# Re-ordering of the per-tile HGRN2 recurrence across the scalar, vector and tensor engines in the projection pass

A Trainium2 kernel in raw Bass, reviewed for correctness before it was run.

## The reference

~~~python
import math
import jax, jax.numpy as jnp
from jax import lax
import numpy as np
D_MODEL = 1024
BATCH = 1
SEQ = 2048
DEPTH = 1
DEC_BATCH = 8
DEC_SEQ = 8
PAST_LEN = 512
PAGE_SIZE = 128
D_ATTN = D_MODEL // 2
D_HGRN = D_MODEL - D_ATTN
D_MIX = D_ATTN + D_HGRN
A_HEADS = 4
A_DV = D_ATTN // A_HEADS
A_DQK = A_DV // 2
ROT_DIM = A_DQK // 4
ROPE_THETA = 500000.0
H_HEADS = 4
H_DK = D_HGRN // H_HEADS
H_DV = D_HGRN // H_HEADS
HGRN_CHUNK = 64
Q_BLOCK = 128
EPS = 1e-6
kernel_name = "hymba_diffattn_hgrn2_step"
def _split_points():
    sizes = [A_HEADS * 2 * A_DQK, A_HEADS * 2 * A_DQK, A_HEADS * A_DV, D_ATTN,
             H_HEADS * H_DK, H_HEADS * H_DK, H_HEADS * H_DV, D_HGRN]
    return [int(c) for c in np.cumsum(sizes)[:-1]]
def _rms_norm(x, g):
    xf = x.astype(jnp.float32)
    y = xf * lax.rsqrt(jnp.mean(xf * xf, axis=-1, keepdims=True) + EPS)
    return (y * g.astype(jnp.float32)).astype(x.dtype)
def _rope(x, pos):
    inv = ROPE_THETA ** (-jnp.arange(0, ROT_DIM, 2, dtype=jnp.float32) / ROT_DIM)
    ang = pos.astype(jnp.float32)[:, None] * inv[None, :]
    cos = jnp.cos(ang)[None, :, None, None, :]
    sin = jnp.sin(ang)[None, :, None, None, :]
    xf = x.astype(jnp.float32)
    half = ROT_DIM // 2
    x1, x2 = xf[..., :half], xf[..., half:ROT_DIM]
    out = jnp.concatenate([x1 * cos - x2 * sin, x2 * cos + x1 * sin, xf[..., ROT_DIM:]], axis=-1)
    return out.astype(x.dtype)
def _mixer_inputs(x, pos, norm_g, w_in, q_norm_g, k_norm_g, lb):
    B, T, _ = x.shape
    h = _rms_norm(x, norm_g)
    aq, ak, av, ag, hq, hf, hi, hg = jnp.split(h @ w_in, _split_points(), axis=-1)
    aq = _rope(_rms_norm(aq.reshape(B, T, A_HEADS, 2, A_DQK), q_norm_g), pos)
    ak = _rope(_rms_norm(ak.reshape(B, T, A_HEADS, 2, A_DQK), k_norm_g), pos)
    av = av.reshape(B, T, A_HEADS, A_DV)
    hq = jax.nn.silu(hq).reshape(B, T, H_HEADS, H_DK)
    f = lb + (1.0 - lb) * jax.nn.sigmoid(hf.astype(jnp.float32))
    logf = jnp.log(f).reshape(B, T, H_HEADS, H_DK)
    hk = (1.0 - f).reshape(B, T, H_HEADS, H_DK)
    hi = hi.reshape(B, T, H_HEADS, H_DV)
    return aq, ak, av, ag, hq, hk, logf, hi, hg
def _diff_attend(q, k, v, q_pos, k_pos, lam):
    s = jnp.einsum('bqhmd,bshmd->bhmqs', q.astype(jnp.float32), k.astype(jnp.float32)) * (A_DQK ** -0.5)
    mask = k_pos[None, :] <= q_pos[:, None]
    s = jnp.where(mask, s, -jnp.inf)
    p = jax.nn.softmax(s, axis=-1)
    w = p[:, :, 0] - lam * p[:, :, 1]
    return jnp.einsum('bhqs,bshd->bqhd', w, v.astype(jnp.float32))
def _prompt_attend(q, k, v, pos, lam):
    B, T = q.shape[:2]
    nb = T // Q_BLOCK
    qb = q.reshape(B, nb, Q_BLOCK, A_HEADS, 2, A_DQK).swapaxes(0, 1)
    pb = pos.reshape(nb, Q_BLOCK)
    o = lax.map(lambda a: _diff_attend(a[0], k, v, a[1], pos, lam), (qb, pb))
    return o.swapaxes(0, 1).reshape(B, T, A_HEADS, A_DV)
def _hgrn2(q, k, logf, v, S0):
    B, T, H, DK = q.shape
    DV = v.shape[-1]
    C = HGRN_CHUNK if T % HGRN_CHUNK == 0 else T
    n = T // C
    def to_chunks(a):
        return a.astype(jnp.float32).reshape(B, n, C, H, a.shape[-1]).swapaxes(0, 1)
    xs = (to_chunks(q), to_chunks(k), to_chunks(logf), to_chunks(v))
    tri = jnp.tril(jnp.ones((C, C), dtype=bool))[None, :, :, None, None]
    def step(S, inp):
        qc, kc, lfc, vc = inp
        b = jnp.cumsum(lfc, axis=1)
        diff = b[:, :, None] - b[:, None, :]
        decay = jnp.exp(jnp.where(tri, diff, -jnp.inf))
        att = jnp.einsum('bthd,bshd,btshd->bhts', qc, kc, decay)
        o = jnp.einsum('bhts,bshv->bthv', att, vc) + jnp.einsum('bthd,bhdv->bthv', qc * jnp.exp(b), S)
        bC = b[:, -1]
        S_new = jnp.exp(bC)[..., None] * S + jnp.einsum('bshd,bshv->bhdv', kc * jnp.exp(bC[:, None] - b), vc)
        return S_new, o
    S_fin, o = lax.scan(step, S0.astype(jnp.float32), xs)
    return o.swapaxes(0, 1).reshape(B, T, H, DV), S_fin
def _merge(x, o_attn, ag, o_hgrn, hg, subln_g, hgrn_norm_g, lam_init, w_out):
    B, T, _ = x.shape
    a = (_rms_norm(o_attn, subln_g) * (1.0 - lam_init)).reshape(B, T, D_ATTN) * jax.nn.silu(ag.astype(jnp.float32))
    r = _rms_norm(o_hgrn, hgrn_norm_g).reshape(B, T, D_HGRN) * jax.nn.silu(hg.astype(jnp.float32))
    mix = jnp.concatenate([a, r], axis=-1).astype(x.dtype)
    return x + mix @ w_out
def setup_inputs(seed: int = 0) -> dict:
    key = jax.random.key(seed)
    ks = jax.random.split(key, 20)
    n_pages = PAST_LEN // PAGE_SIZE
    n_used = DEC_BATCH * n_pages
    n_pool = n_used + max(1, n_used // 4)
    f32 = jnp.float32
    d_in = 2 * A_HEADS * 2 * A_DQK + A_HEADS * A_DV + D_ATTN + 2 * H_HEADS * H_DK + H_HEADS * H_DV + D_HGRN
    page_table = jax.random.permutation(ks[5], n_pool)[:n_used].reshape(DEC_BATCH, n_pages).astype(jnp.int32)
    return {
        "x_prompt": jax.random.normal(ks[0], (BATCH, SEQ, D_MODEL), f32),
        "x_sample": jax.random.normal(ks[1], (DEC_BATCH, DEC_SEQ, D_MODEL), f32),
        "cache_k": jax.random.normal(ks[2], (DEPTH, n_pool, PAGE_SIZE, A_HEADS, 2 * A_DQK), f32),
        "cache_v": jax.random.normal(ks[3], (DEPTH, n_pool, PAGE_SIZE, A_HEADS, A_DV), f32),
        "state_hgrn": 0.5 * jax.random.normal(ks[4], (DEPTH, DEC_BATCH, H_HEADS, H_DK, H_DV), f32),
        "page_table": page_table,
        "norm_g": 1.0 + 0.02 * jax.random.normal(ks[6], (DEPTH, D_MODEL), f32),
        "w_in": jax.random.normal(ks[7], (DEPTH, D_MODEL, d_in), f32) * D_MODEL ** -0.5,
        "q_norm_g": 1.0 + 0.02 * jax.random.normal(ks[8], (DEPTH, A_DQK), f32),
        "k_norm_g": 1.0 + 0.02 * jax.random.normal(ks[9], (DEPTH, A_DQK), f32),
        "lambda_q1": 0.1 * jax.random.normal(ks[10], (DEPTH, A_DQK), f32),
        "lambda_k1": 0.1 * jax.random.normal(ks[11], (DEPTH, A_DQK), f32),
        "lambda_q2": 0.1 * jax.random.normal(ks[12], (DEPTH, A_DQK), f32),
        "lambda_k2": 0.1 * jax.random.normal(ks[13], (DEPTH, A_DQK), f32),
        "subln_g": 1.0 + 0.02 * jax.random.normal(ks[14], (DEPTH, A_DV), f32),
        "hgrn_lb_logits": 0.1 * jax.random.normal(ks[15], (DEPTH + 1, H_HEADS * H_DK), f32),
        "hgrn_norm_g": 1.0 + 0.02 * jax.random.normal(ks[16], (DEPTH, H_DV), f32),
        "w_out": jax.random.normal(ks[17], (DEPTH, D_MIX, D_MODEL), f32) * D_MIX ** -0.5,
    }
def reference(x_prompt, x_sample, cache_k, cache_v, state_hgrn, page_table, norm_g, w_in, q_norm_g,
              k_norm_g, lambda_q1, lambda_k1, lambda_q2, lambda_k2, subln_g, hgrn_lb_logits,
              hgrn_norm_g, w_out):
    Bp, Tp, _ = x_prompt.shape
    Bs, Ts, _ = x_sample.shape
    past_len = page_table.shape[1] * cache_k.shape[2]
    pos_p = jnp.arange(Tp, dtype=jnp.int32)
    pos_s = past_len + jnp.arange(Ts, dtype=jnp.int32)
    kpos_s = jnp.arange(past_len + Ts, dtype=jnp.int32)
    lb_all = jnp.cumsum(jax.nn.softmax(hgrn_lb_logits.astype(jnp.float32), axis=0), axis=0)
    xp, xs = x_prompt, x_sample
    nk_p, nv_p, ns_p, nk_s, nv_s, ns_s = [], [], [], [], [], []
    for l in range(DEPTH):
        lam_init = 0.8 - 0.6 * math.exp(-0.3 * l)
        lam = (jnp.exp(jnp.sum(lambda_q1[l].astype(jnp.float32) * lambda_k1[l].astype(jnp.float32)))
               - jnp.exp(jnp.sum(lambda_q2[l].astype(jnp.float32) * lambda_k2[l].astype(jnp.float32)))
               + lam_init)
        lb = lb_all[l]
        aq, ak, av, ag, hq, hk, lf, hi, hg = _mixer_inputs(xp, pos_p, norm_g[l], w_in[l], q_norm_g[l], k_norm_g[l], lb)
        o_a = _prompt_attend(aq, ak, av, pos_p, lam)
        S0 = jnp.zeros((Bp, H_HEADS, H_DK, H_DV), jnp.float32)
        o_h, S_p = _hgrn2(hq, hk, lf, hi, S0)
        xp = _merge(xp, o_a, ag, o_h, hg, subln_g[l], hgrn_norm_g[l], lam_init, w_out[l])
        nk_p.append(ak.reshape(Bp, Tp, A_HEADS, 2 * A_DQK))
        nv_p.append(av)
        ns_p.append(S_p)
        saq, sak, sav, sag, shq, shk, slf, shi, shg = _mixer_inputs(xs, pos_s, norm_g[l], w_in[l], q_norm_g[l], k_norm_g[l], lb)
        pk = cache_k[l][page_table].reshape(Bs, past_len, A_HEADS, 2, A_DQK)
        pv = cache_v[l][page_table].reshape(Bs, past_len, A_HEADS, A_DV)
        k_all = jnp.concatenate([pk, sak.astype(pk.dtype)], axis=1)
        v_all = jnp.concatenate([pv, sav.astype(pv.dtype)], axis=1)
        so_a = _diff_attend(saq, k_all, v_all, pos_s, kpos_s, lam)
        so_h, S_s = _hgrn2(shq, shk, slf, shi, state_hgrn[l])
        xs = _merge(xs, so_a, sag, so_h, shg, subln_g[l], hgrn_norm_g[l], lam_init, w_out[l])
        nk_s.append(sak.reshape(Bs, Ts, A_HEADS, 2 * A_DQK))
        nv_s.append(sav)
        ns_s.append(S_s)
    return (xp, xs, jnp.stack(nk_p), jnp.stack(nv_p), jnp.stack(ns_p),
            jnp.stack(nk_s), jnp.stack(nv_s), jnp.stack(ns_s))
_drawn_inputs = setup_inputs
def setup_inputs(seed=0):
    import zlib
    import numpy as np
    out = dict(_drawn_inputs(seed))
    spreads = {}
    factors = {'q_norm_g': 8.0,
     'lambda_q1': 200.0,
     'lambda_q2': 59.648,
     'subln_g': 138.518,
     'hgrn_norm_g': 103.83,
     'lambda_k2': 8.0}
    for name, (base, spread) in spreads.items():
        noise = np.random.default_rng([zlib.crc32(name.encode()), seed]).standard_normal(out[name].shape)
        drawn = base * np.exp(spread * noise) if base else spread * noise
        out[name] = __import__('jax').numpy.asarray(drawn.astype(out[name].dtype))
    for name, factor in factors.items():
        out[name] = (out[name] * factor).astype(out[name].dtype)
    return out
~~~

## The kernel before

This version passed the check below.

Parts that the change does not touch are left out, as marked.

~~~python
from contextlib import ExitStack
import numpy as np
import concourse.bass as bass
from concourse import mybir
ALU = mybir.AluOpType
ACT = mybir.ActivationFunctionType
AX = mybir.AxisListType
F32 = mybir.dt.float32
F32R = mybir.dt.float32r
BF16 = mybir.dt.bfloat16
I32 = mybir.dt.int32
P = 128
D = 1024
KD = D // P
SEQ, DEC_B, DEC_T = 2048, 8, 8
NS = DEC_B * DEC_T
NP = SEQ // P
NT = NP + 1
GW = 512
NG = 8
H = 4
DQ = 64
DV = 128
HALF = 8
PAST, PAGE = 512, 128
NPG = PAST // PAGE
N_POOL = 40
EPS = 1e-6
LAM_INIT = 0.2
SCALE = DQ ** -0.5
# ... lines 31 to 49 left out
PIECES = 4
PB = KD // PIECES
# ... lines 52 to 71 left out
BLOCKS = (128, 64, 32, 16, 8, 4)
NL = len(BLOCKS) + 1
LEAF_Q, LEAF_QE, LEAF_K, LEAF_KD = 6, 7, 8, 9
SLOTS = 10
F_MIN = 2.0 ** -62
def level_views(ap, width):
# ... lines 78 to 80 left out
    return v[:, :, 0, :], v[:, :, 1, :], ref
def decay_differences(dve, b, lv, blocks, last, n0=0):
    for slot, width in blocks:
        b_lo, b_up, ref = level_views(b, width)
# ... lines 85 to 94 left out
    return dve.tensor_tensor(lv[:, LEAF_KD - n0, :].rearrange("p (n w) -> p n w", w=last), end, run, ALU.subtract)
def decay_products(pool, lv, q, k, blocks, n0=0):
    for slot, width in blocks:
        e_lo, e_up, _ = level_views(lv[:, slot - n0, :], width)
# ... lines 99 to 107 left out
LAST = NT - 1
EVICT = list(range(NP - 1)) + [LAST, NP - 1]
def pass_projections(nc, io, keep):
    with ExitStack() as ctx:
        def sb(name, shape, dt=F32):
            return ctx.enter_context(nc.sbuf_tensor("h_" + name, shape, dt))
        def sem(name):
            return ctx.enter_context(nc.semaphore("h_" + name))
# ... lines 116 to 154 left out
        psum = ctx.enter_context(nc.psum_tensor("h_banks", [P, 8, GW], F32))
# ... lines 156 to 172 left out
        place = {t: n for n, t in enumerate(EVICT)}
        def half(ap, hf):
            return ap[:, hf * 2 * P:(hf + 1) * 2 * P]
        def col(t):
            return rstd[:, t:t + 1]
        @block.sync
        def _(sp):
# ... lines 180 to 196 left out
            def again(t):
# ... lines 198 to 205 left out
                sp.dma_start(f32(x_lo[t % 2][:, :, :]).rearrange("p k t -> p (k t)"), io["xl_s"][t]).then_inc(s["x2_load"][t % 2], 16)
            def out_rows(t, name):
                return io[name + "_p"][t * P:(t + 1) * P, :] if t < NP else io[name + "_s"][:, :]
            def store_qk(t):
                n, rows = place[t], P if t < NP else NS
                sp.wait_ge(s["qk_rot"], n + 1)
                sp.dma_start(io["q_s"][t * P:t * P + rows, :], qk[0:rows, t % 2, 0:8].rearrange("p a b -> p (a b)")).then_inc(s["store_q"][t % 2], 16)
                sp.dma_start(out_rows(t, "k"), qk[0:rows, t % 2, 8:16].rearrange("p a b -> p (a b)")).then_inc(s["store_q"][t % 2], 16)
            def store_v(t):
                rows = P if t < NP else NS
                sp.wait_ge(s["v_ready"], place[t] + 1)
                sp.dma_start(out_rows(t, "v"), vb[0:rows]).then_inc(s["store_v"], 16)
            def store_g(t):
                rows = P if t < NP else NS
# ... lines 220 to 289 left out
            def store(t):
                sp.wait_ge(s["o_out"], t + 1)
                sp.dma_start(io["mr_s"][t * P:(t + 1) * P, :], o_out).then_inc(s["store"], 16)
            for t in range(2, NT):
                again(t)
# ... lines 295 to 317 left out
        def _(pool):
            def scale_x(t):
                pool.wait_ge(s["xs_load"][t % 2], 16 * (t // 2 + 1))
                pool.tensor_tensor(xs[t % 2], xs[t % 2], wg[:, :, None].broadcast_to([P, KD, P]), ALU.mult).then_inc(s["x_scaled"], 1)
            def rotate(t):
                n, q = place[t], qk[:, t % 2]
                pool.wait_ge(s["qk_norm"], 2 * n + 2)
                pool.tensor_tensor(q.rearrange("p (a h) d -> p a h d", a=2), q.rearrange("p (a h) d -> p a h d", a=2),
                                   qkg[:, :, None, :].broadcast_to([P, 2, 8, DQ]), ALU.mult).then_inc(s["qk_g"], 1)
                pool.wait_ge(s["qk_g"], n + 1)
                tile = rope[:, t:t + 1, :]
# ... lines 329 to 335 left out
                pool.wait_ge(s["qk_t2"], 2 * n + 2)
                pool.tensor_tensor(q[:, :, 0:2 * HALF], rot[:, 0], rot[:, 1], ALU.add).then_inc(s["qk_rot"], 1)
            pool.wait_ge(s["consts"], 16)
            scale_x(0)
# ... lines 340 to 352 left out
            def operands(i):
                for hf in range(2):
                    pool.wait_ge(s["decay"], 2 * i + hf + 1)
                    pool.wait_ge(s["qT"], i + 1)
                    pool.wait_ge(s["f_clamped"], i + 1)
                    decay_products(pool, lv[hf], half(qT, hf), half(kT, hf), all_levels).then_inc(s["operands"], 1)
            def gated(t, pt):
                pool.wait_ge(s["o_norm"], t + 1)
                o3 = o_out.rearrange("p (h v) -> p h v", h=H)
                pool.tensor_tensor(o3, o3, ng[:, None, :].broadcast_to([P, H, DV]), ALU.mult).then_inc(s["o_g"], 1)
                pool.wait_ge(s["o_g"], t + 1)
                pool.wait_ge(s["gate"], t + 1)
                pool.tensor_tensor(o_out, o_out, gate[:, pt], ALU.mult).then_inc(s["o_out"], 1)
            operands(0)
            for t in range(NP - 1):
# ... lines 368 to 371 left out
        def _(act):
# ... lines 373 to 465 left out
            gate_out(NP - 1)
            def gate_input(i, p):
                act.wait_ge(s["proj"][7], i + 1)
                after(act, s["o_out"], i - 1)
                act.activation(gate[:, p], bank[1], ACT.Silu, scale=col(i)).then_inc(s["gate"], 1)
            def inputs_q(i):
                act.wait_ge(s["proj"][4], i + 1)
                after(act, s["qT_ps"], i)
                act.activation(q_tok, bank[0], ACT.Silu, scale=col(i)).then_inc(s["q_tok"], 1)
            def inputs_f(i):
                act.wait_ge(s["proj"][5], i + 1)
                after(act, s["sT_ps"], i)
                act.activation(s_tok, bank[1], ACT.Sigmoid, scale=col(i)).then_inc(s["s_tok"], 1)
            def q_columns(i):
                act.wait_ge(s["qT_ps"], i + 1)
                after(act, s["operands"], 2 * i)
                act.activation(qT, tps.rearrange("p h t -> p (h t)"), ACT.Copy).then_inc(s["qT"], 1)
            def value_input(i, p):
                act.wait_ge(s["proj"][6], i + 1)
                act.activation(v_tok[:, p], bank[0], ACT.Copy, scale=col(i)).then_inc(s["v_tok"], 1)
            def decays(i):
                act.wait_ge(s["f_clamped"], i + 1)
                act.activation(lfT, lfT, ACT.Ln).then_inc(s["log_f"], 1)
            def exps(i, hf):
                act.wait_ge(s["diff"], 2 * i + hf + 1)
                act.activation(lv[hf], lv[hf], ACT.Exp).then_inc(s["decay"], 1)
            def tile_decay(p):
                act.activation(ebc[:, p], bT.rearrange("p (h t) -> p h t", h=H)[:, :, P - 1], ACT.Exp).then_inc(s["ebc"], 1)
            def o_stats(t):
                act.wait_ge(s["av"], 4 * t + 4)
                after(act, s["store"], 16 * t)
                act.activation(o_out, ops.rearrange("p h v -> p (h v)"), ACT.Square).then_inc(s["o_sq"], 1)
                act.wait_ge(s["o_ss"], t + 1)
                act.activation(oss[:, 1], oss[:, 0], ACT.Sqrt, bias=eps[:, 0:1], scale=1.0 / DV).then_inc(s["o_root"], 1)
            def step(t, pt, more):
                i, p = t + 1, 1 - pt
                gate_input(t, pt)
                inputs_q(i)
                inputs_f(i)
                act.wait_ge(s["kdT_ps"], t + 1)
                after(act, s["gain_ps"], t)
                act.activation(kd_tok, kps.rearrange("p h d -> p (h d)"), ACT.Copy).then_inc(s["kd_tok"], 1)
                q_columns(i)
                decays(i)
                if more:
                    exps(i, 0)
                value_input(i, p)
                if more:
                    exps(i, 1)
                    tile_decay(p)
                o_stats(t)
            act.wait_ge(s["x_lo"], NT)
            inputs_q(0)
            pieces(7)
            inputs_f(0)
            act.wait_ge(s["store_q"][0], 32 * 9)
            act.wait_ge(s["store_q"][1], 32 * 8)
            q_columns(0)
            decays(0)
            exps(0, 0)
            value_input(0, 0)
            exps(0, 1)
            tile_decay(0)
            act.wait_ge(s["store_v"], 16 * NT)
            act.wait_ge(s["store_g"], 16 * NT)
            for t in range(NP):
                step(t, t % 2, t < NP - 1)
            gate_input(NP, 0)
        @block.vector
        def _(dve):
            def piece(n):
                b, g = n % PIECES, n // PIECES
                dve.wait_ge(s["w_hi"], n + 1)
                ks = slice(b * PB, (b + 1) * PB)
                dve.tensor_tensor(w_lo[g % 4][:, ks, :], stage[b], f32(w_hi[g % 4][:, ks, :]), ALU.subtract).then_inc(s["w_lo"], 1)
            def pieces(g):
                for n in range(g * PIECES, (g + 1) * PIECES):
                    piece(n)
            def split_x(t):
                dve.wait_ge(s["x_hi"], t + 1)
                dve.tensor_tensor(x_lo[t % 2][:, :, :], xs[t % 2], f32(x_hi[t % 2][:, :, :]), ALU.subtract).then_inc(s["x_lo"], 1)
            def scale_of_x(t):
                dve.wait_ge(s["x_root"], t + 1)
                dve.reciprocal(col(t), ssx[:, 2 + t % 2:3 + t % 2]).then_inc(s["x_rs"], 1)
            def sums_qk(t):
                n = place[t]
                for g in range(2):
                    dve.wait_ge(s["qk_sq"], 2 * n + g + 1)
                    dve.tensor_reduce(ss[:, 0, 8 * g:8 * g + 8], sq[:, g * GW:(g + 1) * GW].rearrange("p (a b) -> p a b", b=DQ),
                                      AX.X, ALU.add).then_inc(s["qk_ss"], 1)
            def norm_qk(t):
                n, p = place[t], t % 2
                dve.wait_ge(s["qk_root"], n + 1)
                dve.reciprocal(ss[:, 2], ss[:, 1]).then_inc(s["qk_rs"], 1)
                dve.wait_ge(s["qk_rs"], n + 1)
                dve.tensor_scalar(ss[:, 2], ss[:, 2], col(t), None, ALU.mult).then_inc(s["qk_rsx"], 1)
                dve.wait_ge(s["qk_rsx"], n + 1)
                after(dve, s["store_q"][p], 32 * (t // 2))
                for g in range(2):
                    dve.tensor_tensor(qk[:, p, 8 * g:8 * g + 8], bank[g + 4 * p].rearrange("p (a b) -> p a b", b=DQ),
                                      ss[:, 2, 8 * g:8 * g + 8, None].broadcast_to([P, 8, DQ]), ALU.mult).then_inc(s["qk_norm"], 1)
            dve.memset(eps[:, :], EPS).then_inc(s["eps"], 1)
            dve.memset(state[:, :, :], 0.0).then_inc(s["state"], 1)
# ... lines 569 to 578 left out
            dve.wait_ge(s["lb"], 1)
            dve.tensor_tensor(lbt[:, 3:5], lbt[:, 0:2], lbt[:, 2, None, :].broadcast_to([P, 2, H]), ALU.subtract).then_inc(s["lb"], 1)
            dve.wait_ge(s["lam_load"], 64)
            dve.tensor_tensor(lam[:, 0:2], lam[:, 0:2], lam[:, 2:4], ALU.mult).then_inc(s["lam"], 1)
            dve.wait_ge(s["lam"], 1)
            dve.tensor_reduce(lam_sum[:, 0:2], lam[:, 0:2, :], AX.X, ALU.add).then_inc(s["lam"], 1)
            dve.wait_ge(s["lb_exp"], 1)
            dve.tensor_tensor(lbt[:, 2], lbt[:, 3], lbt[:, 4], ALU.add).then_inc(s["lb"], 1)
            dve.wait_ge(s["lb"], 3)
            dve.reciprocal(lbt[:, 5], lbt[:, 2]).then_inc(s["lb"], 1)
            dve.wait_ge(s["lb"], 4)
            dve.tensor_tensor(lbt[:, 3:5], lbt[:, 3:5], lbt[:, 5, None, :].broadcast_to([P, 2, H]), ALU.mult).then_inc(s["lb"], 1)
            dve.wait_ge(s["lam"], 3)
            dve.tensor_tensor(lam_sum[:, 2:3], lam_sum[:, 1:2], lam_sum[:, 0:1], ALU.subtract).then_inc(s["lam"], 1)
# ... lines 593 to 618 left out
            pieces(5)
            pieces(6)
            pieces(7)
            def keep_pairs(t, h):
                n = 4 * t + h
                dve.wait_ge(s["levels"], n + 1)
                after(dve, s["att"], n)
                dve.tensor_tensor(masked, lps[:, 0:NL, :], mask[:, :, :], ALU.mult).then_inc(s["masked"], 1)
                dve.wait_ge(s["masked"], n + 1)
                if h >= 2:
                    dve.wait_ge(s["av"], n - 1)
                dve.tensor_reduce(att[:, h % 2], masked.rearrange("p l t -> p t l"), AX.X, ALU.add).then_inc(s["att"], 1)
            def forget(i):
                dve.wait_ge(s["sT_ps"], i + 1)
                after(dve, s["operands"], 2 * i)
                for h in range(H):
                    last = dve.tensor_scalar(lfT[:, h * P:(h + 1) * P], sps[:, h, :], lbt[:, 4, h:h + 1], lbt[:, 3, h:h + 1],
                                             ALU.mult, ALU.add)
                last.then_inc(s["f"], 1)
                dve.wait_ge(s["f"], i + 1)
                dve.tensor_scalar(kT, lfT, -1.0, 1.0, ALU.mult, ALU.add)
                dve.tensor_scalar(lfT, lfT, F_MIN, None, ALU.max).then_inc(s["f_clamped"], 1)
            def cumulate(i):
                dve.wait_ge(s["log_f"], i + 1)
                after(dve, s["ebc"], i)
                for h in range(H):
                    cols = slice(h * P, (h + 1) * P)
                    last = dve.tensor_tensor_scan(bT[:, cols], lfT[:, cols], lfT[:, cols], 0.0, ALU.add, ALU.bypass)
                last.then_inc(s["cumsum"], 1)
                dve.wait_ge(s["cumsum"], i + 1)
            def differences(i, t):
                for hf in range(2):
                    if t is not None:
                        dve.wait_ge(s["av"], 4 * t + 2 * hf + 2)
                        dve.wait_ge(s["kdT_ps"], t + 1)
                    decay_differences(dve, half(bT, hf), lv[hf], all_levels, P).then_inc(s["diff"], 1)
            def o_norm(t):
                o3 = o_out.rearrange("p (h v) -> p h v", h=H)
                dve.wait_ge(s["o_sq"], t + 1)
                dve.tensor_reduce(oss[:, 0], o3, AX.X, ALU.add).then_inc(s["o_ss"], 1)
                dve.wait_ge(s["o_root"], t + 1)
                dve.reciprocal(oss[:, 2], oss[:, 1]).then_inc(s["o_rs"], 1)
                dve.wait_ge(s["o_rs"], t + 1)
                dve.tensor_tensor(o3, ops, oss[:, 2, :, None].broadcast_to([P, H, DV]), ALU.mult).then_inc(s["o_norm"], 1)
            def carry(t, pt):
                dve.wait_ge(s["gain_ps"], t + 1)
                dve.wait_ge(s["ebc"], t + 1)
                for h in range(H):
                    last = dve.scalar_tensor_tensor(out=state[:, h], in0=state[:, h], scalar=ebc[:, pt, h:h + 1], in1=tps[:, h, :],
                                                    op0=ALU.mult, op1=ALU.add)
                last.then_inc(s["state"], 1)
            dve.wait_ge(s["lb"], 5)
            for p in range(2):
                dve.wait_ge(s["store_q"][p], 32 * (9 - p))
            forget(0)
            cumulate(0)
            differences(0, None)
            def step(t, pt, more):
                i = t + 1
                keep_pairs(t, 0)
                keep_pairs(t, 1)
                keep_pairs(t, 2)
                forget(i)
                keep_pairs(t, 3)
                if more:
                    cumulate(i)
                    differences(i, t)
                o_norm(t)
                carry(t, pt)
            dve.wait_ge(s["mask"], 1)
            for t in range(NP):
                step(t, t % 2, t < NP - 1)
        @block.tensor
        def _(pe):
            def job(g, t):
                p, n = t % 2, place[t]
                pe.wait_ge(s["x_lo"], t + 1)
                if t >= 2:
                    before = place[t - 2] + 1
                    if g < 2:
                        pe.wait_ge(s["qk_norm"], 2 * before)
                    elif g == 2:
                        pe.wait_ge(s["v_ready"], before)
                    else:
                        pe.wait_ge(s["g_ready"], before)
                for b in range(PIECES):
                    if t == 0:
                        pe.wait_ge(s["w_lo"], g * PIECES + b + 1)
                    mm = product_quarter(pe, bank[g + 4 * p], x_hi[p], x_lo[p], w_hi[g], w_lo[g], b)
                mm.then_inc(s["proj"][g], 1)
            for g in range(4):
                job(g, 0)
                job(g, 1)
            for t in range(2, NP - 1):
                for g in range(4):
                    job(g, t)
            job(0, NP - 1)
            job(0, LAST)
            for g in range(1, 4):
                job(g, LAST)
                job(g, NP - 1)
            def group(i, p, g, halves=(0, 1)):
                if 0 in halves:
                    pe.wait_ge(s["x2_load"][p], 32 * (i // 2 + 1))
# ... lines 723 to 730 left out
                if 1 in halves:
                    mm.then_inc(s["proj"][4 + g], 1)
            def head_columns(i, t):
                pe.wait_ge(s["q_tok"], i + 1)
                after(pe, s["state"], i)
# ... lines 736 to 743 left out
            def levels(t, h):
                c = slice((h % 2) * P, (h % 2) * P + P)
                l = lv[h // 2]
                pe.wait_ge(s["operands"], 2 * t + h // 2 + 1)
                after(pe, s["masked"], 4 * t + h)
                for n in range(NL - 1):
                    pe.matmul(lps[:, n, :], l[:, n, c], l[:, n, c], start=True, stop=True)
                pe.matmul(lps[:, NL - 1, :], l[:, LEAF_K, c], l[:, LEAF_Q, c], start=True, stop=True).then_inc(s["levels"], 1)
            def out_rows(t, pt, h):
                c = slice((h % 2) * P, (h % 2) * P + P)
                pe.wait_ge(s["att"], 4 * t + h + 1)
                pe.wait_ge(s["state"], t + 1)
                after(pe, s["o_norm"], t)
                pe.wait_ge(s["v_tok"], t + 1)
                pe.matmul(ops[:, h, :], att[:, h % 2], v_tok[:, pt, h * DV:(h + 1) * DV], start=True, stop=False)
                pe.matmul(ops[:, h, :], lv[h // 2][:, LEAF_QE, c], state[:, h], start=False, stop=True).then_inc(s["av"], 1)
            def key_rows(t):
                pe.wait_ge(s["operands"], 2 * t + 2)
                after(pe, s["kd_tok"], t)
                for h in range(H):
                    c = slice((h % 2) * P, (h % 2) * P + P)
                    mm = pe.transpose(kps[:, h, :], lv[h // 2][:, LEAF_KD, c], ident[:, :])
                mm.then_inc(s["kdT_ps"], 1)
            def gains(t, pt):
                pe.wait_ge(s["kd_tok"], t + 1)
                pe.wait_ge(s["qT"], t + 2)
                for h in range(H):
                    mm = pe.matmul(tps[:, h, :], kd_tok[:, h * P:(h + 1) * P], v_tok[:, pt, h * DV:(h + 1) * DV],
                                   start=True, stop=True)
                mm.then_inc(s["gain_ps"], 1)
            def step(t, pt):
                i, p = t + 1, 1 - pt
                group(i, p, 0)
                levels(t, 0)
                group(i, p, 1, (0,))
                levels(t, 1)
                out_rows(t, pt, 0)
                group(i, p, 1, (1,))
                levels(t, 2)
                key_rows(t)
                out_rows(t, pt, 1)
                head_columns(i, t)
                levels(t, 3)
                out_rows(t, pt, 2)
                group(i, p, 2, (0,))
                out_rows(t, pt, 3)
                group(i, p, 2, (1,))
                group(i, p, 3, (0,))
                gains(t, pt)
                group(i, p, 3, (1,))
            group(0, 0, 0)
            group(0, 0, 1)
            pe.wait_ge(s["v_ready"], NT)
            pe.wait_ge(s["qk_norm"], 2 * NT)
            pe.wait_ge(s["g_ready"], NT)
            head_columns(0, None)
            group(0, 0, 2)
            group(0, 0, 3)
            for t in range(NP):
                step(t, t % 2)
NEG = -1e30
TILES = list(range(1, NP, 2)) + list(range(NP - 2, -1, -2))
def pass_attention(nc, io, keep):
    with ExitStack() as ctx:
        def sb(name, shape, dt=F32):
            return ctx.enter_context(nc.sbuf_tensor("p_" + name, shape, dt))
        def sem(name):
            return ctx.enter_context(nc.semaphore("p_" + name))
        def ps(name, shape):
            return ctx.enter_context(nc.psum_tensor("p_" + name, shape, F32))
        ident, nlam = keep[0], keep[2]
        K_hi, K_lo = (sb(n, [P, H, SEQ], F32R) for n in ("K_hi", "K_lo"))
        V = sb("V", [P, NP, H * DV])
        qk_in = sb("qk_in", [P, 4, GW])
        Q_hi = [sb(f"Q_hi{p}", [P, H, P], F32R) for p in range(2)]
        Q_lo = [sb(f"Q_lo{p}", [P, H, P], F32R) for p in range(2)]
        sc = [sb(f"scores{m}", [P, 4 - m, SEQ]) for m in range(2)]
        WT = sb("WT", [P, 2, 4, P])
        mask = sb("mask", [P, 4 * P])
        zero = sb("zero", [P, 4 * P])
        mx = sb("mx", [P, 2, 2, 4])
# ... lines 825 to 943 left out
        def _(dve):
# ... lines 945 to 949 left out
            def rows(n):
# ... lines 951 to 956 left out
                for c, (c0, w) in enumerate(chunks[u]):
                    for m in range(2):
# ... lines 959 to 961 left out
                        dve.tensor_tensor_reduce(sc[m][:, n % (4 - m), c0:c0 + w], sps[k % 4][:, 0:w], add, SCALE, -3e38,
                                                 ALU.add, ALU.max, mx[:, n % 2, m, c:c + 1]).then_inc(s["sps_read"], 1)
                dve.wait_ge(s["sps_read"], first_sc[n] + 2 * len(chunks[u]))
                if n >= 2:
                    dve.wait_ge(s["exp"], 2 * n - 2)
                dve.tensor_reduce(nmx[:, n % 2, :], mx[:, n % 2, :, 0:last + 1], AX.X, ALU.max, negate=True).then_inc(s["neg_max"], 1)
            def combine(n):
                u, h = divmod(n, H)
# ... lines 970 to 976 left out
                dve.scalar_tensor_tensor(out=sc[0][:, n % 4, 0:w], in0=sc[1][:, n % 3, 0:w], scalar=coef[:, h:h + 1],
                                         in1=sc[0][:, n % 4, 0:w], op0=ALU.mult, op1=ALU.add).then_inc(s["weights"], 1)
            def out_rows(u):
                dve.reciprocal(r0[:, :], ls[:, u % 2, 0, :]).then_inc(s["r0"], 1)
                dve.wait_ge(s["r0"], u + 1)
# ... lines 982 to 984 left out
                dve.tensor_tensor(ob[:, u % 2].rearrange("p (h v) -> p h v", h=H), ops[u % 2][:, :, :],
                                  r0[:, :, None].broadcast_to([P, H, DV]), ALU.mult).then_inc(s["out"], 1)
            dve.wait_ge(s["zero"], 1)
            for r in tile_raw[0]:
# ... lines 989 to 1060 left out
def pass_samples(nc, io, keep):
    with ExitStack() as ctx:
        def sb(name, shape, dt=F32):
            return ctx.enter_context(nc.sbuf_tensor("s_" + name, shape, dt))
        def sem(name):
            return ctx.enter_context(nc.semaphore("s_" + name))
        def ps(name, shape):
            return ctx.enter_context(nc.psum_tensor("s_" + name, shape, F32))
        ident, nlam, w_out = keep[0], keep[2], keep[3]
        NK = PAST + DEC_T
        AHEAD = 3
# ... lines 1072 to 1076 left out
        Q = sb("Q", [P, DEC_B, H, 32])
        K_new = sb("K_new", [P, H, NS])
        KT = sb("KT", [P, 2, H, PAST])
        sc = sb("sc", [P, 2, NK])
        PT = sb("PT", [P, 2, NPG + 1, P])
# ... lines 1082 to 1104 left out
        S = sb("S", [P, DEC_B, H, DV])
# ... lines 1106 to 1130 left out
        def _(sp):
# ... lines 1132 to 1147 left out
            for j in range(DEC_B):
                if j == AHEAD:
# ... lines 1150 to 1153 left out
                    sp.dma_start(io["s_s"].rearrange("b h d v -> d (b h) v"), S[:, :, :, :].rearrange("p b h v -> p (b h) v")).then_inc(s["r_store"], 16)
                    sp.wait_ge(s["o_out"], 1)
                    sp.dma_start(io["mr_s"][NP * P:NP * P + NS, :], o_rows[0:NS, :]).then_inc(s["r_store"], 16)
                if j >= AHEAD:
# ... lines 1158 to 1174 left out
        def _(pool):
# ... lines 1176 to 1178 left out
            pool.wait_ge(s["decay"], 1)
            decay_products(pool, lv, qT[:, :], kT[:, :], levels, n0).then_inc(s["operands"], 1)
            for h in range(H):
                if h >= 2:
                    pool.wait_ge(s["gain_ps"], h - 1)
                pool.tensor_tensor(v_own[:, h % 2], v_tok[:, None, h * DV:(h + 1) * DV].broadcast_to([P, DEC_B, DV]),
                                   runs[:, :, None].broadcast_to([P, DEC_B, DV]), ALU.mult).then_inc(s["v_own"], 1)
            pool.wait_ge(s["o_norm"], 1)
            r3 = o_rows[:, :].rearrange("p (h v) -> p h v", h=H)
            pool.tensor_tensor(r3, r3, ng[:, None, :].broadcast_to([P, H, DV]), ALU.mult).then_inc(s["o_g"], 1)
            pool.wait_ge(s["o_g"], 1)
            pool.tensor_tensor(o_rows[:, :], o_rows[:, :], gate[:, :], ALU.mult).then_inc(s["o_out"], 1)
        @block.scalar
        def _(act):
            act.wait_ge(s["diff"], 1)
            act.activation(lv[:, :, :], lv[:, :, :], ACT.Exp).then_inc(s["decay"], 1)
            act.activation(ebc[:, :, :], bT[:, :].rearrange("p (h b t) -> p h b t", h=H, t=DEC_T)[:, :, 0:DEC_B, DEC_T - 1],
                           ACT.Exp).then_inc(s["ebc"], 1)
            act.wait_ge(s["kdT_ps"], 1)
            act.activation(kd_tok[:, :], kps[:, :, :].rearrange("p h d -> p (h d)"), ACT.Copy).then_inc(s["kd_tok"], 1)
            act.wait_ge(s["av"], H)
            act.wait_ge(s["eps"], 1)
            act.activation(sq[:, :], rps[:, :, :].rearrange("p h v -> p (h v)"), ACT.Square).then_inc(s["o_sq"], 1)
            act.wait_ge(s["o_ss"], 1)
            act.activation(oss[:, 1], oss[:, 0], ACT.Sqrt, bias=eps[:, 0:1], scale=1.0 / DV).then_inc(s["o_root"], 1)
            def keys_out(j):
                for g in range(NPG):
# ... lines 1206 to 1217 left out
        def _(dve):
# ... lines 1219 to 1224 left out
            dve.wait_ge(s["cumsum"], 1)
            decay_differences(dve, bT[:, :], lv, levels, DEC_T, n0).then_inc(s["diff"], 1)
            dve.wait_ge(s["operands"], 1)
            for h in range(H):
# ... lines 1229 to 1231 left out
                dve.wait_ge(s["masked"], h + 1)
                dve.tensor_reduce(att[:, h], masked[:, :, :].rearrange("p l t -> p t l"), AX.X, ALU.add).then_inc(s["att"], 1)
                if h >= 2:
                    dve.wait_ge(s["av"], h - 1)
                dve.tensor_tensor(qe[:, h % 2], lv[:, LEAF_QE - n0, None, h * P:(h + 1) * P].broadcast_to([P, DEC_B, P]), own[:, :, :],
                                  ALU.mult).then_inc(s["qe"], 1)
            dve.wait_ge(s["state_load"], 16)
            dve.wait_ge(s["ebc"], 1)
            for h in range(H):
                dve.wait_ge(s["av"], h + 1)
                dve.tensor_tensor(S[:, :, h], S[:, :, h], ebc[:, h, :, None].broadcast_to([P, DEC_B, DV]), ALU.mult).then_inc(s["scaled"], 1)
                dve.wait_ge(s["scaled"], h + 1)
                dve.wait_ge(s["gain_ps"], h + 1)
# ... lines 1245 to 1247 left out
            r3 = o_rows[:, :].rearrange("p (h v) -> p h v", h=H)
            dve.wait_ge(s["o_sq"], 1)
            dve.tensor_reduce(oss[:, 0], sq[:, :].rearrange("p (h v) -> p h v", h=H), AX.X, ALU.add).then_inc(s["o_ss"], 1)
            dve.wait_ge(s["o_root"], 1)
            dve.reciprocal(oss[:, 2], oss[:, 1]).then_inc(s["o_rs"], 1)
            dve.wait_ge(s["o_rs"], 1)
            dve.tensor_tensor(r3, rps[:, :, :], oss[:, 2, :, None].broadcast_to([P, H, DV]), ALU.mult).then_inc(s["o_norm"], 1)
            dve.wait_ge(s["consts"], 32)
            dve.wait_ge(s["zero"], 2)
            dve.scalar_tensor_tensor(out=sign[:, :], in0=is_map[:, 1:2], scalar=nlam[:, 0:1], in1=is_map[:, 0:1],
                                     op0=ALU.mult, op1=ALU.add).then_inc(s["sign"], 1)
            dve.wait_ge(s["new_ps"], 1)
            for m in range(2):
# ... lines 1261 to 1277 left out
            def out_part(j):
# ... lines 1279 to 1285 left out
                if j >= 2:
                    dve.wait_ge(s["part_store"][b], 16 * (j // 2))
                dve.tensor_scalar(part[:, b], ops[:, b, 0:DV], coef[:, b:b + 1], None, ALU.mult).then_inc(s["part"], 1)
            for j in range(DEC_B + 1):
                if j < DEC_B:
# ... lines 1291 to 1300 left out
                    if j >= 2:
                        dve.wait_ge(s["exp"], j - 1)
                    dve.tensor_reduce(nmx[:, b:b + 1], mx[:, b, :], AX.X, ALU.max, negate=True).then_inc(s["neg_max"], 1)
                if j >= 1:
                    weights_out(j - 1)
                    out_part(j - 1)
        @block.tensor
        def _(pe):
            pe.wait_ge(s["operands"], 1)
            for h in range(H):
                mm = pe.transpose(kps[:, h, :], lv[:, LEAF_KD - n0, h * P:(h + 1) * P], ident[:, :])
            mm.then_inc(s["kdT_ps"], 1)
            def products(h):
                c = slice(h * P, (h + 1) * P)
                if h >= 1:
                    pe.wait_ge(s["masked"], h)
                for a, (n, _) in enumerate(levels):
                    pe.matmul(lps[:, a, :], lv[:, n - n0, c], lv[:, n - n0, c], start=True, stop=True)
                pe.matmul(lps[:, 2, :], lv[:, LEAF_K - n0, c], lv[:, LEAF_Q - n0, c], start=True, stop=True).then_inc(s["levels"], 1)
            products(0)
            for h in range(H):
# ... lines 1322 to 1327 left out
                for b in range(DEC_B):
                    mm = pe.matmul(rps[:, h, :], qe[:, h % 2, b, :], S[:, b, h, :], start=False, stop=(b == DEC_B - 1))
                mm.then_inc(s["av"], 1)
            pe.wait_ge(s["kd_tok"], 1)
            for h in range(H):
# ... lines 1333 to 1341 left out
            pe.wait_ge(s["state"], H)
            pe.wait_ge(s["o_norm"], 1)
            pe.wait_ge(s["new"], 32)
            for n in range(2):
# ... lines 1346 to 1403 left out
def pass_output(nc, io, keep):
    with ExitStack() as ctx:
        def sb(name, shape, dt=F32):
            return ctx.enter_context(nc.sbuf_tensor("y_" + name, shape, dt))
        def sem(name):
            return ctx.enter_context(nc.semaphore("y_" + name))
        def ps(name, shape):
            return ctx.enter_context(nc.psum_tensor("y_" + name, shape, F32))
# ... lines 1412 to 1478 left out
        def _(pool):
            def gates(i, p, j):
                o3 = o_in[:, p].rearrange("p (h v) -> p h v", h=H)
                pool.wait_ge(s["o_norm"], i + 1)
                pool.tensor_tensor(o3, o3, ng[:, 1, None, :].broadcast_to([P, H, DV]), ALU.mult).then_inc(s["o_g"], 1)
                pool.wait_ge(s["o_g"], i + 1)
                pool.wait_ge(s["ga_load"][p], j * 16 + 16)
# ... lines 1486 to 1573 left out
def build_program(nc, io):
    with ExitStack() as ctx:
        ident = ctx.enter_context(nc.sbuf_tensor("ident", [P, P], F32))
        rstd = ctx.enter_context(nc.sbuf_tensor("rstd", [P, 32], F32))
        nlam = ctx.enter_context(nc.sbuf_tensor("nlam", [P, 16], F32))
# ... lines 1579 to 1581 left out
        w_out = ctx.enter_context(nc.sbuf_tensor("w_out", [P, 2, KD, GW], F32))
        pass_samples(nc, io, keep + (w_out,))
        pass_output(nc, io, keep + (w_out,))
def rotary_table():
    inv = (np.float32(500000.0) ** (-np.arange(0, 2 * HALF, 2, dtype=np.float32) / np.float32(2 * HALF))).astype(np.float32)
    pos = np.concatenate([np.arange(SEQ), PAST + np.tile(np.arange(DEC_T), DEC_B), np.zeros(P - NS)]).astype(np.float32)
# ... lines 1588 to 1591 left out
def shape_constants():
# ... lines 1593 to 1602 left out
    return {
        "rope": rotary_table(), "level_mask": level, "causal": causal, "new_mask": new_mask, "is_map": is_map,
        "run_go": np.tile((t % DEC_T != 0).astype(np.float32)[None], (P, 1)),
        "runs": (t[:, None] // DEC_T == np.arange(DEC_B)[None]).astype(np.float32),
        "own": np.tile((t[None] // DEC_T == np.arange(DEC_B)[:, None]).astype(np.float32)[None], (P, 1, 1)),
    }
_OUTS = {"y_p": (SEQ, D), "y_s": (NS, D), "k_p": (SEQ, GW), "v_p": (SEQ, GW), "s_p": (H, P, DV),
         "k_s": (NS, GW), "v_s": (NS, GW), "s_s": (DEC_B, H, P, DV)}
_SCRATCH = {"q_s": (NT * P, GW), "ga_s": (NT * P, GW), "o_s": (NT * P, GW), "mr_s": (NT * P, GW), "part_s": (DEC_B, P, DV),
            "hq_s": (P, GW), "hk_s": (P, GW), "hl_s": (P, GW), "hv_s": (P, GW), "hg_s": (P, GW),
            "xh_s": (NT, P, D), "xl_s": (NT, P, D)}
def kernel(**inputs):
# ... lines 1615 to 1635 left out
    for name, v in arrays.items():
        v = np.ascontiguousarray(v)
        fed[f"in_{name}"] = v
        io[name] = nc.dram_tensor(f"in_{name}", v.shape, mybir.dt.from_np(v.dtype), kind="ExternalInput").ap()
    for name, shape in _OUTS.items():
        io[name] = nc.dram_tensor(f"out_{name}", shape, F32, kind="ExternalOutput").ap()
    for name, shape in _SCRATCH.items():
        io[name] = nc.dram_tensor(f"tmp_{name}", shape, F32, kind="Internal").ap()
# ... lines 1644 to 1651 left out
~~~

## The change

The change re-times the software pipeline of the HGRN2 part of `pass_projections`. The output statistics, the normalisation and the state update of tile t move into step t+1, and the decay differences are issued one half at a time, so that the next tile's exponentials start earlier. On the tensor engine the next tile's projections and head transposes come sooner, and the last head's output rows go behind the gains and the gate projection. The gate is evaluated in the step that projects it, and on the scalar and vector engines an epilogue after the loop drains the last tile.

~~~diff
--- before.py
+++ after.py
@@ -498,40 +498,42 @@
                 act.wait_ge(s["o_ss"], t + 1)
                 act.activation(oss[:, 1], oss[:, 0], ACT.Sqrt, bias=eps[:, 0:1], scale=1.0 / DV).then_inc(s["o_root"], 1)
             def step(t, pt, more):
                 i, p = t + 1, 1 - pt
-                gate_input(t, pt)
                 inputs_q(i)
+                if t >= 1:
+                    o_stats(t - 1)
                 inputs_f(i)
+                q_columns(i)
+                decays(i)
                 act.wait_ge(s["kdT_ps"], t + 1)
                 after(act, s["gain_ps"], t)
                 act.activation(kd_tok, kps.rearrange("p h d -> p (h d)"), ACT.Copy).then_inc(s["kd_tok"], 1)
-                q_columns(i)
-                decays(i)
+                value_input(i, p)
                 if more:
                     exps(i, 0)
-                value_input(i, p)
+                gate_input(i, p)
                 if more:
                     exps(i, 1)
                     tile_decay(p)
-                o_stats(t)
             act.wait_ge(s["x_lo"], NT)
             inputs_q(0)
             pieces(7)
             inputs_f(0)
             act.wait_ge(s["store_q"][0], 32 * 9)
             act.wait_ge(s["store_q"][1], 32 * 8)
             q_columns(0)
             decays(0)
+            value_input(0, 0)
             exps(0, 0)
-            value_input(0, 0)
+            gate_input(0, 0)
             exps(0, 1)
             tile_decay(0)
             act.wait_ge(s["store_v"], 16 * NT)
             act.wait_ge(s["store_g"], 16 * NT)
             for t in range(NP):
                 step(t, t % 2, t < NP - 1)
-            gate_input(NP, 0)
+            o_stats(NP - 1)
         @block.vector
         def _(dve):
             def piece(n):
                 b, g = n % PIECES, n // PIECES
@@ -645,22 +647,22 @@
                     cols = slice(h * P, (h + 1) * P)
                     last = dve.tensor_tensor_scan(bT[:, cols], lfT[:, cols], lfT[:, cols], 0.0, ALU.add, ALU.bypass)
                 last.then_inc(s["cumsum"], 1)
                 dve.wait_ge(s["cumsum"], i + 1)
-            def differences(i, t):
-                for hf in range(2):
-                    if t is not None:
-                        dve.wait_ge(s["av"], 4 * t + 2 * hf + 2)
-                        dve.wait_ge(s["kdT_ps"], t + 1)
-                    decay_differences(dve, half(bT, hf), lv[hf], all_levels, P).then_inc(s["diff"], 1)
+            def differences(i, t, hf):
+                if t is not None:
+                    dve.wait_ge(s["av"], 4 * t + 2 * hf + 2)
+                    dve.wait_ge(s["kdT_ps"], t + 1)
+                decay_differences(dve, half(bT, hf), lv[hf], all_levels, P).then_inc(s["diff"], 1)
+            def o_sums(t):
+                dve.wait_ge(s["o_sq"], t + 1)
+                dve.tensor_reduce(oss[:, 0], o_out.rearrange("p (h v) -> p h v", h=H), AX.X, ALU.add).then_inc(s["o_ss"], 1)
             def o_norm(t):
-                o3 = o_out.rearrange("p (h v) -> p h v", h=H)
-                dve.wait_ge(s["o_sq"], t + 1)
-                dve.tensor_reduce(oss[:, 0], o3, AX.X, ALU.add).then_inc(s["o_ss"], 1)
                 dve.wait_ge(s["o_root"], t + 1)
                 dve.reciprocal(oss[:, 2], oss[:, 1]).then_inc(s["o_rs"], 1)
                 dve.wait_ge(s["o_rs"], t + 1)
-                dve.tensor_tensor(o3, ops, oss[:, 2, :, None].broadcast_to([P, H, DV]), ALU.mult).then_inc(s["o_norm"], 1)
+                dve.tensor_tensor(o_out.rearrange("p (h v) -> p h v", h=H), ops, oss[:, 2, :, None].broadcast_to([P, H, DV]),
+                                  ALU.mult).then_inc(s["o_norm"], 1)
             def carry(t, pt):
                 dve.wait_ge(s["gain_ps"], t + 1)
                 dve.wait_ge(s["ebc"], t + 1)
                 for h in range(H):
@@ -671,24 +673,33 @@
             for p in range(2):
                 dve.wait_ge(s["store_q"][p], 32 * (9 - p))
             forget(0)
             cumulate(0)
-            differences(0, None)
+            differences(0, None, 0)
+            differences(0, None, 1)
             def step(t, pt, more):
                 i = t + 1
+                if t >= 1:
+                    carry(t - 1, 1 - pt)
+                    o_sums(t - 1)
                 keep_pairs(t, 0)
+                if t >= 1:
+                    o_norm(t - 1)
                 keep_pairs(t, 1)
+                forget(i)
                 keep_pairs(t, 2)
-                forget(i)
+                if more:
+                    cumulate(i)
+                    differences(i, t, 0)
                 keep_pairs(t, 3)
                 if more:
-                    cumulate(i)
-                    differences(i, t)
-                o_norm(t)
-                carry(t, pt)
+                    differences(i, t, 1)
             dve.wait_ge(s["mask"], 1)
             for t in range(NP):
                 step(t, t % 2, t < NP - 1)
+            carry(NP - 1, 1)
+            o_sums(NP - 1)
+            o_norm(NP - 1)
         @block.tensor
         def _(pe):
             def job(g, t):
                 p, n = t % 2, place[t]
@@ -773,25 +784,25 @@
                 mm.then_inc(s["gain_ps"], 1)
             def step(t, pt):
                 i, p = t + 1, 1 - pt
                 group(i, p, 0)
+                group(i, p, 1, (0,))
                 levels(t, 0)
-                group(i, p, 1, (0,))
+                group(i, p, 1, (1,))
                 levels(t, 1)
                 out_rows(t, pt, 0)
-                group(i, p, 1, (1,))
+                head_columns(i, t)
+                group(i, p, 2, (0,))
                 levels(t, 2)
                 key_rows(t)
                 out_rows(t, pt, 1)
-                head_columns(i, t)
+                group(i, p, 2, (1,))
                 levels(t, 3)
                 out_rows(t, pt, 2)
-                group(i, p, 2, (0,))
-                out_rows(t, pt, 3)
-                group(i, p, 2, (1,))
                 group(i, p, 3, (0,))
                 gains(t, pt)
                 group(i, p, 3, (1,))
+                out_rows(t, pt, 3)
             group(0, 0, 0)
             group(0, 0, 1)
             pe.wait_ge(s["v_ready"], NT)
             pe.wait_ge(s["qk_norm"], 2 * NT)
~~~

## The check

The check is the build for the chip, then a run in the instruction-level simulator with its race detector on. The run must end, and the outputs must be finite and agree with the reference within bounds. The ways it can end:

A. it passes
B. a data race: two accesses to the same memory (SBUF, PSUM or DRAM) that nothing orders, a PSUM bank conflict among them
C. a semaphore race: a wait that different increments can meet, or an increment or clear that is not ordered with a wait and can change what the wait sees
D. deadlock or hang: instructions wait on each other for ever, whether the build finds the cycle, the simulator stops, or the run times out
E. NaN or inf turns up in an output or on the way
F. wrong values: finite, but they differ from the reference by more than the check allows
G. a read of memory that was never written or still holds another tile's data, or an access out of bounds
H. the build refuses the kernel: no space, an operand or instruction that the hardware rules do not allow, or a check of the builder such as low-precision accumulation
I. the chip stops the program with an error

## The review, before the run

Notation: i = t+1, NP = 16.

**state (written by DVE `carry`, read by PE `out_rows`).** This is the riskiest place.
- `out_rows(t, pt, h)` multiplies by `state[:, h]` and must see the value before `carry(t)`. Its wait `pe.wait_ge(s["state"], t + 1)` only proves that `carry(t-1)` is done. It does not hold `carry(t)` back.
- `carry(t)` waits on `s["gain_ps"] >= t + 1` and `s["ebc"] >= t + 1`.
- In the old order all four `out_rows` preceded `gains`. Also, `carry(t)` followed `o_norm(t)`, whose chain needed `av` = 4t+4. Both orderings are now gone: PE issues `gains(t, pt)`, `group(i, p, 3, (1,))`, then `out_rows(t, pt, 3)`.
- For t = 0..14 one edge remains. DVE ends the step with `differences(i, t, 1)`, which waits `av >= 4 * t + 4`, and `carry(t)` opens the next step.
- For t = 15, `more` is false, so `differences` is skipped. The last `av` wait on DVE is in `keep_pairs(15, 3)`: n = 63, so `av >= 62`, which covers only heads 0 and 1.
- `carry(NP - 1, 1)` follows, needing `gain_ps >= 16` and `ebc >= 16`. `ebc` reached 16 in step 14. `gain_ps` reaches 16 before the second half of the gate projection and before `out_rows(15, 1, 3)`.
- Head 2 is safe, since its rows precede `gains` in PE order. For head 3, DVE writes `state[:, 3]` and PE reads it with no order between them.
- `out_rows(15, 1, 3)` needs `state >= 16`, which is already true, so nothing on the PE side helps either. DVE will probably write first, which would also make head 3 of the last prompt tile wrong.
- `o_sums(NP - 1)` does wait for `o_sq`, hence for `av` = 64, but it comes after `carry`.

**lv.** Each half is rewritten only after `av >= 4t+2hf+2` and `kdT_ps >= t+1`. In PE order this covers levels, leaf rows and key rows. Safe.

**tps.** `head_columns(i)` waits `state >= i`, so `carry(t-1)` has read it. `gains(t)` waits `qT >= t+2`. Safe.

**ops and o_out.** PE waits `o_norm >= t` before new rows. `Square` waits for the previous store. `o_sums` and `o_norm` follow on `o_sq` and `o_root`. Safe.

**qT, kT, lfT.** `q_columns` and `forget` wait `operands >= 2i`. Safe.

**v_tok, kd_tok.** `proj[6]` fires after all of the previous PE step. `kd_tok` waits `gain_ps >= t`. Safe.

**gate.** It is called for tiles 0..16, once each. `gate_input(i, p)` waits `o_out >= i-1`, which frees the slot of tile i-2. `gate_input(0, 0)` now runs before the `store_v` and `store_g` waits. That is safe only if `gate[:, 0]` shares no bytes with those staging buffers, and the declarations are not shown.

**Deadlock.**
- `o_norm(t-1)` now sits behind `keep_pairs(t, 0)`, which needs `operands(t)`. Pool must therefore run `operands(t+1)` before `gated(t)`. Those lines are left out, but that is the order the old schedule favoured.
- ACT `o_stats(t-1)` needs `o_ss` = t. DVE supplies it after `carry(t-1)`, whose inputs come from step t-1 or earlier. No cycle.
- PE `head_columns` before `key_rows` needs `q_tok`, presumably `s_tok`, and `state`; ACT supplies the first two earlier.
- On SP, `again(t)` opens each trip, so the stores behind it in a trip should not block that trip's loads.

**Shapes, counts, numerics.** The arithmetic is unchanged. `o_sq`, `o_ss`, `o_root`, `o_norm` and `state` keep their totals (16, 16, 16, 16 and 17).

Least trust: `carry(NP - 1, 1)` in the vector epilogue against the relocated `out_rows(t, pt, 3)`.

A 4%, B 85%, C 1%, D 6%, E 0%, F 3%, G 1%, H 0%, I 0%.

Forecast: B.

## The result

The version failed with a data race.

~~~text
RaceCondition: Single-core race (core 0)
WRITE(h_state) without proper synchronization with prior op READ(h_state) which is PE instruction #4104, but this WRITE is only synchronized with PE instructions through #4090.
Prior Instruction I-8852 :  PE Matmult out=[dt.float32@h_banks_set+3968:[[4096, 128], [1, 128]]] in=[dt.float32@h_state_set+384:[[512, 128], [1, 128]], dt.float32@h_stage_or_levels_set+4480:[[5120, 128], [1, 128]]] start_tensor_calc=False stop_tensor_calc=True tile_size=(128, 128) tile_position=(0, 0)  update:S[h_av]++1
Current Instruction I-3933 : DVE TensorScalarPtr out=[dt.float32@h_state_set+384:[[512, 128], [1, 128]]] in=[dt.float32@h_state_set+384:[[512, 128], [1, 128]], dt.float32@h_ebc_set+7:[[8, 128], [1, 1]], dt.float32@h_banks_set+3456:[[4096, 128], [1, 128]]] op0=AluOpType.mult reverse0=False op1=AluOpType.add reverse1=False apply_transpose=False is_tensor_scalar_addr=False is_scalar_tensor_tensor=True is_tensor_tensor_scan=False negate_second_output=False  update:S[h_state]++1
~~~

## The repair

A later version passed the same check. Against the failing version:

~~~diff
--- before.py
+++ after.py
@@ -659,18 +659,19 @@
             def o_norm(t):
                 dve.wait_ge(s["o_root"], t + 1)
                 dve.reciprocal(oss[:, 2], oss[:, 1]).then_inc(s["o_rs"], 1)
                 dve.wait_ge(s["o_rs"], t + 1)
                 dve.tensor_tensor(o_out.rearrange("p (h v) -> p h v", h=H), ops, oss[:, 2, :, None].broadcast_to([P, H, DV]),
                                   ALU.mult).then_inc(s["o_norm"], 1)
             def carry(t, pt):
                 dve.wait_ge(s["gain_ps"], t + 1)
                 dve.wait_ge(s["ebc"], t + 1)
+                dve.wait_ge(s["av"], 4 * t + 4)
                 for h in range(H):
                     last = dve.scalar_tensor_tensor(out=state[:, h], in0=state[:, h], scalar=ebc[:, pt, h:h + 1], in1=tps[:, h, :],
                                                     op0=ALU.mult, op1=ALU.add)
                 last.then_inc(s["state"], 1)
             dve.wait_ge(s["lb"], 5)
             for p in range(2):
                 dve.wait_ge(s["store_q"][p], 32 * (9 - p))
             forget(0)
             cumulate(0)
~~~

## Why

**The fault.** `carry(t)` overwrites `state[:, h]` on the vector engine. `out_rows(t, pt, h)` reads the old value on the tensor engine, in `pe.matmul(ops[:, h, :], lv[h // 2][:, LEAF_QE, c], state[:, h], start=False, stop=True)`. The read must come first. `carry` waits only on `gain_ps >= t + 1` and `ebc >= t + 1`. Neither proves that head 3 has been read once the tensor step ends `gains(t, pt)`, `group(i, p, 3, (1,))`, `out_rows(t, pt, 3)`.

Before the change two things ordered the pair on every trip. All four `out_rows` preceded `gains`, so `gain_ps` covered them. In addition `carry(t)` followed `o_norm(t)`, which waited for `o_sq`, and `o_stats(t)` produces that only after `av >= 4t + 4`. For head 3 the change removed both.

**Why only the last trip.** For t = 0 to 14, `differences(i, t, 1)` waits `av >= 4 * t + 2 * 1 + 2`, which is 4t+4, and `carry(t)` comes later in vector order. At t = 15, `more` is false and that call is skipped. The strongest `av` wait left is in `keep_pairs(15, 3)`: n = 63, so 62, the end of head 1. `carry(NP - 1, 1)` then runs once `gain_ps` is 16. The wait of `out_rows` on `state >= 16` is already met by `carry(14)` and holds nothing back. `o_sums(NP - 1)` does imply `av` = 64, but it stands after `carry`.

**The message.** Both accesses are at `h_state+384`, which is 3 × 128, head 3. The scalar is `h_ebc+7`, which is slot 1 × 4 + 3, so `pt` = 1 and t is odd. The only odd tile without the edge is 15. The in1 operand, `h_banks+3456`, is 6 × 512 + 384; the matmul output, +3968, is 7 × 512 + 384. They fit head 3 of `tps` and `ops` in adjacent banks.

The vector write is ordered through PE #4090 and the read is #4104. With `gain_ps` as the last tensor-engine semaphore that `carry` waits on, #4090 should be the last matmul of `gains`. The second half of the gate projection and the `att` matmul then lie between. The body of `group` is left out, so the count of 14 is not worked out line by line. Head 2 is not reported, which agrees with its rows standing before `gains`.

**The repair.** The one added line, `dve.wait_ge(s["av"], 4 * t + 4)` in `carry`, removes the fault. `av` is raised on the state-reading matmul itself, four times per tile, so at t = 15 the wait for 64 means that head 3 has finished reading. This is a true order, not a silenced check. For t = 0 to 14 the value has already been awaited by `differences(i, t, 1)`, so there the line is redundant.

It closes no cycle. From the vector engine, `out_rows(15, 1, 3)` needs `att` = 64, from `keep_pairs(15, 3)`, `state >= 16`, from `carry(14)`, and the `o_norm` count of tile 14, from `o_norm(14)`. All three precede `carry(15)` in vector order. The repaired version passed with every re-ordering kept, so the moves of `gate_input`, `value_input`, `o_stats` and `head_columns` brought no fault of their own.

**Not settled.** The message shows that no order exists, not which access would win, nor whether any value in that run was wrong. Putting `out_rows(t, pt, 3)` back ahead of `gains` should also restore the edge (not run).

## On a chip

It could do harm on a chip: if the vector engine writes `state[:, 3]` first, the last prompt tile's head 3 is multiplied by the already updated state and gives finite, wrong rows. This rests on the code and on the Trainium skill's "Trainium Architecture — The Big Picture", which says that the engines synchronise only through semaphores and that unsynchronised access to the same memory is a real hazard. Which access would come first on a chip was not run.

## The review in hindsight

The review named both the letter and the cause. The deciding step was to look for what still ordered `carry` after the old edges were gone, and then to follow that edge into the trip that lacks it: "For t = 15, `more` is false, so `differences` is skipped." It backed this with numbers, `av >= 62` against the 64 needed, and separated head 2 from head 3 by the place of `gains` in tensor order. The tool's offset 384 agrees with head 3.

One remark went further than the evidence: "DVE will probably write first". No timing was worked out for it, and the message lists the read as the prior operation. The race does not depend on it. The 6% kept for a deadlock is answered by the repaired version, which ran to its end with the same schedule.

## What to carry to other kernels

When a reader is moved behind an instruction whose semaphore the writer waits on, that semaphore no longer covers the read. Look for the wait that now does, and prefer one raised by the last reader itself. If the ordering comes only from a neighbouring call under a condition such as `more`, work out the trip where the condition is false, usually the last one and its epilogue. A wait by the reader on the writer's count shows that earlier writes are done; it never holds the next write back.
